# A change to a kernel

A Trainium2 kernel in Tile for eight cores. Each change is traced through the code before it is run; then its result is given, and at the end why.

## The inputs

From the reference program:

~~~python
D_MODEL = 1024
BATCH = 1
SEQ = 256
DEPTH = 2
N_HEADS = 16
HEAD_DIM = D_MODEL // N_HEADS
MOBA_BLOCK = 256
MOBA_TOPK = 3
Q_CHUNK = 32
ROPE_THETA = 10000.0
RWKV_HEAD = 64
RWKV_HEADS = D_MODEL // RWKV_HEAD
DECAY_LORA = 64
AAA_LORA = 64
GATE_LORA = 128
LNX_EPS = 64e-5
D_FF = ((8 * D_MODEL // 3 + 127) // 128) * 128
CONV_WIDTH = 3
N_MIXERS = 2
N_ATTN_LAYERS = (DEPTH + N_MIXERS - 1) // N_MIXERS
N_RWKV_LAYERS = DEPTH // N_MIXERS
RMS_EPS = 1e-6
kernel_name = 'moba_rwkv7_convffn_hybrid'
_first_inputs = setup_float32
_narrow_inputs = setup_float32
~~~

The reference program's inputs, by name, type and shape, before any split over the cores:

~~~text
x: bfloat16 [1, 256, 1024]
norm_mix: bfloat16 [2, 1024]
norm_ffn: bfloat16 [2, 1024]
norm_final: bfloat16 [1024]
attn_w_qkv: bfloat16 [1, 1024, 3072]
attn_w_o: bfloat16 [1, 1024, 1024]
rwkv_mu: bfloat16 [1, 6, 1024]
rwkv_w_rkv: bfloat16 [1, 3, 1024, 1024]
rwkv_w0: bfloat16 [1, 1024]
rwkv_w1: bfloat16 [1, 1024, 64]
rwkv_w2: bfloat16 [1, 64, 1024]
rwkv_a0: bfloat16 [1, 1024]
rwkv_a1: bfloat16 [1, 1024, 64]
rwkv_a2: bfloat16 [1, 64, 1024]
rwkv_g1: bfloat16 [1, 1024, 128]
rwkv_g2: bfloat16 [1, 128, 1024]
rwkv_k_k: bfloat16 [1, 1024]
rwkv_k_a: bfloat16 [1, 1024]
rwkv_r_k: bfloat16 [1, 16, 64]
rwkv_lnx_w: bfloat16 [1, 1024]
rwkv_lnx_b: bfloat16 [1, 1024]
rwkv_w_o: bfloat16 [1, 1024, 1024]
ffn_w_gate: bfloat16 [2, 1024, 2816]
ffn_w_up: bfloat16 [2, 1024, 2816]
ffn_conv_w: bfloat16 [2, 3, 2816]
ffn_conv_b: bfloat16 [2, 2816]
ffn_w_down: bfloat16 [2, 2816, 1024]
~~~

## The kernel

This version passes the check below.

~~~python
import contextlib
import itertools
import math
import ml_dtypes
import numpy as np
import concourse.bass as bass
from concourse import mybir
BF = mybir.dt.bfloat16
F32 = mybir.dt.float32
HF = mybir.dt.float16
I32 = mybir.dt.int32
ALU = mybir.AluOpType
ACTF = mybir.ActivationFunctionType
AX = mybir.AxisListType
CORES = ("core_a", "core_b", "hbm")
S, D, FL = 256, 1024, 352
KT = 8
MT = ((0, 128), (128, 128), (256, 96))
HS = 64.0
XS = 16.0
KAPPA = math.exp(-0.5)
def input_shard_spec():
    return {
        "attn_w_o": (None, None, CORES),
        "rwkv_w_rkv": (None, None, None, CORES),
        "rwkv_w0": (None, CORES),
        "rwkv_w2": (None, None, CORES),
        "rwkv_a0": (None, CORES),
        "rwkv_a2": (None, None, CORES),
        "rwkv_g2": (None, None, CORES),
        "rwkv_k_k": (None, CORES),
        "rwkv_k_a": (None, CORES),
        "rwkv_r_k": (None, CORES, None),
        "rwkv_lnx_w": (None, CORES),
        "rwkv_lnx_b": (None, CORES),
        "rwkv_w_o": (None, None, CORES),
        "ffn_w_gate": (None, None, CORES),
        "ffn_w_up": (None, None, CORES),
        "ffn_conv_w": (None, None, CORES),
        "ffn_conv_b": (None, CORES),
        "ffn_w_down": (None, None, CORES),
    }
def _constants():
    p = np.arange(128)
    d = p % 64
    inv = 1.0 / (10000.0 ** (np.arange(0, 64, 2, dtype=np.float32) / 64.0))
    ang = inv[d % 32][:, None] * np.arange(S, dtype=np.float32)[None, :]
    cos, sin = np.cos(ang), np.sin(ang)
    sign = np.where(d < 32, -1.0, 1.0)[:, None]
    rope = np.stack([cos, sign * sin], axis=1).astype(np.float16)
    eye = np.eye(128, dtype=np.float32)
    i, j = p[:, None], p[None, :]
    causal = np.where(j > i, np.float32(-1e30), np.float32(0.0))
    same64 = (i // 64) == (j // 64)
    j64, i64 = p[:, None] % 64, np.arange(64)[None, :]
    same16 = (j64 // 16) == (i64 // 16)
    e64 = (j64 == i64).astype(np.float32)
    cols = [
        eye,
        causal,
        same64.astype(np.float32),
        np.concatenate([(j64 < i64) & same16, (i64 < j64) & same16], axis=1).astype(np.float32),
        np.concatenate([(i64 < j64) & ~same16, e64 - 1.0 / 64], axis=1).astype(np.float32),
        np.concatenate([j64 < i64, j64 <= i64], axis=1).astype(np.float32),
        np.concatenate([e64, e64], axis=1),
    ]
    names = ["same64", "ul16", "locen", "mk", "eye64r"]
    return np.concatenate(cols, axis=1).astype(ml_dtypes.bfloat16), names, rope
def kernel(tc, ins, outs):
    nc = tc.nc
    out = outs[0]
    V, A, G, T = nc.vector, nc.scalar, nc.gpsimd, nc.tensor
    cb_np, cnames, rope_np = _constants()
    with tc.sbuf_pool(name="w", bufs=1) as W, tc.psum_pool(name="ps", bufs=8) as PS:
        _body(tc, nc, ins, out, W, PS, V, A, G, T, cb_np, cnames, rope_np)
def _body(tc, nc, ins, out, W, PS, V, A, G, T, cb_np, cnames, rope_np):
    stack = contextlib.ExitStack()
    pools = [W]
    def phase(name):
        stack.close()
        pools[0] = stack.enter_context(tc.sbuf_pool(name=name, bufs=1, reuse_waits="tile"))
    def sb(name, shape, dt=BF, tag=None):
        return pools[0].tile(list(shape), dt, name=name, tag=tag or name)
    def wsb(name, shape, dt=BF, tag=None):
        return W.tile(list(shape), dt, name=name, tag=tag or name)
    def ps(name, dt=F32):
        return PS.tile([128, 512 if dt == F32 else 1024], dt, name=name, tag="ps")
    def mm(o, l, r, start=True, stop=True):
        return T.matmul(o, l, r, start=start, stop=stop)
    def act(o, i, f=ACTF.Copy, **k):
        return A.activation(o, i, f, **k)
    groups = [list(range(8))]
    pid = nc.sync.partition_id()
    pid128 = pid * 128
    phase("attn")
    x_sb = sb("x_sb", [128, 2, D])
    nc.scalar.dma_start(out=x_sb[:, 0, :], in_=ins["x"][0, 0:128, :])
    nc.scalar.dma_start(out=x_sb[:, 1, :], in_=ins["x"][0, 128:256, :])
    cb_d = nc.inline_tensor(cb_np, name="cbf")
    rope_d = nc.inline_tensor(rope_np, name="ropef")
    eyeh = wsb("eyeh", [128, 128], HF)
    eyeb = wsb("eyeb", [128, 128])
    eyef = wsb("eyef_t", [128, 128], F32)
    nc.sync.dma_start(out=eyeb[:], in_=cb_d[:, 0:128])
    nmr = wsb("nmr", [8, 128])
    nc.sync.dma_start(out=nmr[:], in_=ins["norm_mix"][0:1, :].rearrange("l (j p) -> (l j) p", p=128))
    cbt = wsb("cbt", [128, len(cnames), 128])
    C = {n: cbt[:, k, :] for k, n in enumerate(cnames)}
    eye = eyeb[:]
    C2 = {n: C[n] for n in ("mk", "eye64r")}
    C2["mk"] = C2["mk"].rearrange("p (a t) -> p a t", a=2)
    C["u16"], C["l16"] = C["ul16"][:, 0:64], C["ul16"][:, 64:128]
    C["lo16"], C["cen"] = C["locen"][:, 0:64], C["locen"][:, 64:128]
    C["uin"], C["eye64"] = C["mk"][:, 64:128], C["eye64r"][:, 0:64]
    zc = wsb("zc", [128, 2, 128])
    wqkv = sb("wqkv", [128, 3, KT, 128])
    rope = sb("rope", [128, 2, S], HF)
    def load_qkv(n):
        nc.sync.dma_start(
            out=wqkv[:, n, :, :],
            in_=ins["attn_w_qkv"][0, :, bass.ds(pid128 + n * D, 128)].rearrange("(j p) c -> p j c", p=128))
    load_qkv(0)
    load_qkv(1)
    nc.sync.dma_start(out=rope[:], in_=rope_d[:, :, :])
    load_qkv(2)
    nc.sync.dma_start(out=zc[:, 1, :], in_=cb_d[:, 128:256])
    xs = sb("xs", [128, 2, 128])
    wo = [wsb("wo0", [128, KT, 128]), wsb("wo1", [128, KT, 128])]
    wg = [wsb(f"wg{l}", [128, KT, FL]) for l in range(2)]
    wu = [wsb(f"wu{l}", [128, KT, FL]) for l in range(2)]
    wd = [wsb(f"wd{l}", [128, 8, 3, 128]) for l in range(2)]
    wall = wsb("wall", [128, KT, 640])
    l2 = wsb("l2", [128, 128])
    g2 = wsb("g2", [128, 128])
    gfin = wsb("gfin", [128, 128])
    def ld(out, in_, after=None):
        i = nc.sync.dma_start(out=out, in_=in_)
        if after is not None:
            tc.add_manual_dep(i.ins, after.ins.name,
                              mybir.DependencyInfo(mybir.DependencyClass.Sync, mybir.DependencyReason.DATA),
                              reason="pace the loads")
    def load_cb(after=None):
        ld(cbt[:], cb_d[:, 256:].rearrange("p (n c) -> p n c", c=128), after)
    def load_gu(l, after=None):
        ld(wg[l][:], ins["ffn_w_gate"][l, :, :].rearrange("(j p) c -> p j c", p=128), after)
        ld(wu[l][:], ins["ffn_w_up"][l, :, :].rearrange("(j p) c -> p j c", p=128), after)
    def load_down(l, after=None, ms=(0, 1, 2)):
        dv = ins["ffn_w_down"][l, :, :].rearrange("(r f) c -> f r c", r=8)
        for m in ms:
            o, w = MT[m]
            ld(wd[l][0:w, :, m, :], dv[o:o + w, :, :], after)
    def load_rkv(ns, after=None):
        for n in ns:
            c = (256, 128, 384)[n]
            ld(wall[:, :, c:c + 128], ins["rwkv_w_rkv"][0, n, :, :].rearrange("(j p) c -> p j c", p=128), after)
    def load_lora(after=None):
        for nme, c, n in (("rwkv_w1", 0, 64), ("rwkv_a1", 64, 64)):
            ld(wall[:, :, c:c + n], ins[nme][0, :, :].rearrange("(j p) c -> p j c", p=128), after)
    def load_g1(after=None):
        ld(wall[:, :, 512:640], ins["rwkv_g1"][0, :, :].rearrange("(j p) c -> p j c", p=128), after)
    def load_wo1(after=None):
        ld(wo[1][:], ins["rwkv_w_o"][0, :, :].rearrange("(j p) c -> p j c", p=128), after)
        ld(gfin[:], ins["norm_final"][bass.ds(pid128, 128)].partition_broadcast(128), after)
    vec = wsb("vec", [96, 128])
    vec2 = wsb("vec2", [8, FL])
    gv = wsb("gv", [4, 128])
    V.memset(vec[:], 0.0)
    V.memset(gv[:], 0.0)
    NR = {}
    row = 0
    def vrow(name, ap, n):
        nonlocal row
        nc.gpsimd.dma_start(out=vec[row:row + n, :], in_=ap)
        NR[name] = row
        row += n
    vrow("mu", ins["rwkv_mu"][0, :, :].rearrange("l (j p) -> (l j) p", p=128), 48)
    for nme in ("rwkv_w0", "rwkv_a0", "rwkv_k_k", "rwkv_k_a", "rwkv_lnx_w", "rwkv_lnx_b"):
        vrow(nme, ins[nme][:, :], 1)
    vrow("rwkv_r_k", ins["rwkv_r_k"][:, :, :].rearrange("a h n -> a (h n)"), 1)
    nc.gpsimd.dma_start(out=vec2[0:6, :], in_=ins["ffn_conv_w"][:, :, :].rearrange("l c p -> (l c) p"))
    nc.gpsimd.dma_start(out=vec2[6:8, :], in_=ins["ffn_conv_b"][:, :])
    load_gu(0)
    ld(xs[:], ins["x"][0, :, bass.ds(pid128, 128)].rearrange("(i p) c -> p i c", p=128))
    ld(wo[0][:], ins["attn_w_o"][0, :, :].rearrange("(j p) c -> p j c", p=128))
    ld(gv[0:1, :], ins["norm_ffn"][0:1, bass.ds(pid128, 128)])
    ld(gv[1:2, :], ins["norm_mix"][1:2, bass.ds(pid128, 128)])
    ld(gv[2:3, :], ins["norm_ffn"][1:2, bass.ds(pid128, 128)])
    def load_mix(after):
        load_down(0, after)
        load_lora(after)
        load_rkv((1,), after)
        load_cb(after)
        ld(l2[0:64, :], ins["rwkv_w2"][0, :, :], after)
        ld(l2[64:128, :], ins["rwkv_a2"][0, :, :], after)
        ld(g2[:], ins["rwkv_g2"][0, :, :], after)
    e_attn = wsb("e_attn", [128, 2, 8, 128], HF)
    e_h = [wsb(f"e_h{k}", [128, 2, 8, 128], HF) for k in range(3)]
    e_ss = [wsb(f"e_ss{k}", [8, S]) for k in range(3)]
    e_act = [[wsb(f"e_act{l}_{m}", [128, 8, S], HF) for m in range(3)] for l in range(2)]
    e_z = wsb("e_z", [128, 2, 8, 128], HF)
    e_fin = wsb("e_fin", [128, 2, 8, 65], F32)
    shared = [e_attn, e_fin, e_z] + e_h + e_ss + e_act[0] + e_act[1]
    with tc.collective(replica_groups=groups, shared_outs=[t[:] for t in shared], sems=21) as cc:
        sems = list(cc.sems)
        stack2 = contextlib.ExitStack()
        stack2.enter_context(tc.manual_schedule(
            engines={mybir.EngineType.PE, mybir.EngineType.Activation, mybir.EngineType.DVE, mybir.EngineType.Pool}))
        def send(dst, src, pat):
            s = sems.pop(0)
            inc = cc.remote_dma_broadcast_einops(dst, src, remote_sem=s, repeat=pat)
            cc.wait_inc(s, inc, acquire=[dst])
        def ag(dst, src):
            send(dst, src, "R p f -> S p R f")
        cst = wsb("cst", [128, 4], F32)
        V.memset(cst[:, 2:3], math.log(XS))
        V.memset(cst[:, 0:1], 1e-6)
        V.memset(cst[:, 1:2], 64e-5)
        V.memset(cst[:, 3:4], math.log(HS))
        def rsqrt(o, i, eps, scale=1.0, post=None):
            act(o, i, ACTF.Ln, scale=scale, bias=cst[:, eps:eps + 1])
            if post is None:
                act(o, o, ACTF.Exp, scale=-0.5)
            else:
                act(o, o, ACTF.Exp, scale=-0.5, bias=post)
        A.preload_act_table_set("natural_log_exp_and_others")
        wcount = itertools.count()
        zt = wsb("zt", [128, S], HF)
        V.memset(zt[:], 0.0)
        def warm(n, w=S):
            p = ps(f"warm{next(wcount)}")
            return [mm(p[:, 0:w], zt[:, 0:128], zt[:, 0:w]) for _ in range(n)]
        warm(10)
        V.memset(zc[:, 0, :], 0.0)
        ones = wsb("ones", [8, 128])
        V.memset(ones[:], 1.0)
        onesd = wsb("onesd", [128, 1])
        V.memset(onesd[:], 1.0 / D)
        nmt = ps("nmt", BF)
        T.transpose(nmt[:, 0:8], nmr[:], eyeb[0:8, 0:8])
        nm0 = wsb("nm0", [128, 8], F32)
        V.tensor_scalar(out=nm0[:], in0=nmt[:, 0:8], scalar1=1.0 / XS, scalar2=None, op0=ALU.mult)
        V.tensor_copy(eyef[:], eyeb[:])
        V.tensor_copy(eyeh[:], eyeb[:])
        gsel = wsb("gsel", [128, 3], F32)
        vc = wsb("vc", [128, 96], F32)
        vc2 = wsb("vc2", [128, 24], F32)
        def columns():
            vt = ps("vt", BF)
            T.transpose(vt[:, 0:96], vec[:], eye[0:96, 0:96])
            V.tensor_copy(vc[:], vt[:, 0:96])
            vt2 = ps("vt2", BF)
            for m, (o, w) in enumerate(MT):
                T.transpose(vt2[0:w, 8 * m:8 * m + 8], vec2[:, o:o + w], eye[0:8, 0:8])
            V.tensor_copy(vc2[:, 0:16], vt2[:, 0:16])
            V.tensor_copy(vc2[0:96, 16:24], vt2[0:96, 16:24])
            pgv = ps("pgv", BF)
            T.transpose(pgv[:, 0:4], gv[:], eye[0:4, 0:4])
            V.tensor_scalar(out=gsel[:], in0=pgv[:, 0:3], scalar1=1.0 / HS, scalar2=None, op0=ALU.mult)
        def col(name, k=0, n=1, p=128):
            return vc[0:p, NR[name] + k:NR[name] + k + n]
        ss = sb("ss", [128, 2], F32)
        rs = sb("rs", [128, 2], F32)
        junk = sb("junk", [128, D])
        xT = sb("xT", [128, KT, S], HF)
        onesf = wsb("onesf", [128, S], F32)
        V.memset(onesf[:], 1.0)
        wrot = sb("wrot", [128, 2, KT, 128])
        x3 = [ps(f"xt{i}", BF)[:, :].rearrange("p (k t) -> p k t", t=128) for i in range(2)]
        def turn(i):
            for k in range(KT):
                T.transpose(x3[i][:, k, :], x_sb[:, i, k * 128:(k + 1) * 128], eyeb[:])
        def xin(i, k, n):
            V.tensor_tensor(out=xT[:, k:k + n, i * 128:(i + 1) * 128], in0=x3[i][:, k:k + n, :],
                            in1=nm0[:, k:k + n].unsqueeze(2).to_broadcast([128, n, 128]), op=ALU.mult)
        def rotate(n):
            V.tensor_copy(wrot[:, n, :, :].rearrange("p k (h x f) -> p (k h) x f", h=2, x=2),
                          wqkv[:, n, :, :].rearrange("p k (h x f) -> p (k h) x f", h=2, x=2)[:, :, ::-1, :])
        turn(0)
        warm(3)
        turn(1)
        xin(0, 0, 4)
        xin(0, 4, 4)
        for i in range(2):
            act(junk[:], x_sb[:, i, :], ACTF.Square, accum_out=ss[:, i:i + 1])
        rotate(0)
        xin(1, 0, 5)
        rsqrt(rs[:], ss[:], 0, scale=1.0 / D, post=cst[:, 2:3])
        for k in (5, 6, 7):
            act(xT[:, k, 128:256], x3[1][:, k, :], ACTF.Copy, scale=nm0[:, k:k + 1])
        rsb = sb("rsb", [128, 2, 128], F32)
        G.tensor_copy(rsb[:], rs[:].unsqueeze(2).to_broadcast([128, 2, 128]))
        prb = ps("prb")
        rpr = sb("rpr", [128, 2, S], F32)
        pq = [ps("pq0"), ps("pq1")]
        prt = [ps("prt0"), ps("prt1")]
        rt1 = sb("rt1", [128, 2, S], F32)
        rt2 = sb("rt2", [128, 2, S], F32)
        qr = sb("qr", [128, 2, S], HF)
        def qmm(p, w, i):
            for k in range(KT):
                mm(p[:, 128 * i:128 * i + 128], w[:, k, :], xT[:, k, 128 * i:128 * i + 128],
                   i == 0 and k == 0, i == 1 and k == KT - 1)
        def roped(n):
            sc_ = 0.125 if n == 0 else 1.0
            V.scalar_tensor_tensor(out=rt1[:, n, :], in0=pq[n][:, 0:S], scalar=sc_, in1=rpr[:, 0, :], op0=ALU.mult, op1=ALU.mult)
            V.scalar_tensor_tensor(out=rt2[:, n, :], in0=prt[n][:, 0:S], scalar=sc_, in1=rpr[:, 1, :], op0=ALU.mult, op1=ALU.mult)
            V.tensor_tensor(out=qr[:, n, :], in0=rt1[:, n, :], in1=rt2[:, n, :], op=ALU.add)
        warm(5)
        qmm(pq[0], wqkv[:, 0], 0)
        qmm(prt[0], wrot[:, 0], 0)
        qmm(pq[0], wqkv[:, 0], 1)
        qmm(prt[0], wrot[:, 0], 1)
        for i in range(2):
            mm(prb[:, i * 128:(i + 1) * 128], rsb[:, i, :], eyef[:])
        rotate(1)
        for j in range(2):
            V.tensor_tensor(out=rpr[:, j, :], in0=prb[:, 0:S], in1=rope[:, j, :], op=ALU.mult)
        roped(0)
        for w, p in ((wqkv, pq), (wrot, prt)):
            for k in range(KT):
                mm(p[1][:, 0:S], w[:, 1, k, :], xT[:, k, :], k == 0, k == KT - 1)
        roped(1)
        vv = sb("vv", [128, 2, 128], HF)
        for i in range(2):
            pv = ps(f"pv{i}")
            for k in range(KT):
                mm(pv[:, 0:128], xT[:, k, i * 128:(i + 1) * 128], wqkv[:, 2, k, :], k == 0, k == KT - 1)
            act(vv[:, i, :], pv[:, 0:128], ACTF.Copy, scale=rs[:, i:i + 1])
        nmx = sb("nmx", [128, 4], F32)
        sm = sb("sm", [128, 4], F32)
        rsm = sb("rsm", [128, 4], F32)
        pr, sc, dgn = {}, {}, {}
        order = [(0, 0), (0, 1), (1, 0), (1, 1)]
        for i, h in order:
            w, n = 128 * (i + 1), 2 * i + h
            sc[n] = ps(f"sc{n}")
            mm(sc[n][:, 0:w], eye, zc[:, 1 - i:2, :].rearrange("p a b -> p (a b)"), True, False)
        for i, h in order:
            w, n = 128 * (i + 1), 2 * i + h
            hp = slice(64 * h, 64 * h + 64)
            mm(sc[n][:, 0:w], qr[hp, 0, i * 128:(i + 1) * 128], qr[hp, 1, 0:w], False, True)
        def rowmax(n):
            w = 128 * (n // 2 + 1)
            V.tensor_reduce(out=nmx[:, n:n + 1], in_=sc[n][:, 0:w], axis=AX.X, op=ALU.max, negate=True)
            pr[n] = sb(f"pr{n}", [128, w], HF)
            act(pr[n][:], sc[n][:, 0:w], ACTF.Exp, bias=nmx[:, n:n + 1], accum_out=sm[:, n:n + 1])
        def diag(n, eng=V):
            V.reciprocal(rsm[:, n:n + 1], sm[:, n:n + 1])
            dgn[n] = sb(f"dgn{n}", [128, 128], HF)
            eng.tensor_scalar(out=dgn[n][:], in0=eyeh[:], scalar1=rsm[:, n:n + 1], scalar2=1.0, op0=ALU.mult, op1=ALU.mult)
        pt = [ps("pt0"), ps("pt1")]
        pT = [sb("pT0", [128, 2, 128], HF), sb("pT1", [128, 2, 2, 128], HF)]
        po = [ps("po0"), ps("po1")]
        aT = sb("aT", [128, 2, 128], HF)
        rowmax(0)
        rowmax(1)
        rowmax(2)
        diag(0)
        diag(1)
        rowmax(3)
        warm(7)
        for h in range(2):
            mm(pt[0][:, 128 * h:128 * h + 128], pr[h][:], dgn[h][:])
        act(pT[0][:], pt[0][:, 0:S].rearrange("p (h t) -> p h t", h=2))
        diag(2)
        warm(3)
        for h in range(2):
            hp = slice(64 * h, 64 * h + 64)
            mm(po[0][hp, 0:128], vv[:, 0, hp], pT[0][:, h, :])
        V.tensor_copy(aT[:, 0, :], po[0][:, 0:128])
        ag(e_attn[:, 0], aT[:, 0, :])
        diag(3)
        for h in range(2):
            for a in range(2):
                mm(pt[1][:, 256 * h + 128 * a:256 * h + 128 * a + 128], pr[2 + h][:, 128 * a:128 * a + 128], dgn[2 + h][:])
        for h, e in ((0, A), (1, V)):
            src = pt[1][:, 256 * h:256 * h + 256].rearrange("p (a t) -> p a t", a=2)
            if e is A:
                act(pT[1][:, h], src)
            else:
                V.tensor_copy(pT[1][:, h], src)
        warm(3)
        for h in range(2):
            hp = slice(64 * h, 64 * h + 64)
            mm(po[1][hp, 0:128], vv[:, 0, hp], pT[1][:, h, 0, :], True, False)
            mm(po[1][hp, 0:128], vv[:, 1, hp], pT[1][:, h, 1, :], False, True)
        V.tensor_copy(aT[:, 1, :], po[1][:, 0:128])
        ag(e_attn[:, 1], aT[:, 1, :])
        columns()
        hf = [wsb(f"hf{k}", [128, S], F32) for k in range(3)]
        def emit_h(k, ph, gcol, halves=None):
            hb = wsb(f"hb{k}", [128, 2, 128], HF, tag="hb")
            sq = wsb(f"sq{k}", [128, 2, 128], tag="sq")
            pss = None
            for i in range(2):
                if halves is not None:
                    halves(i)
                act(hb[:, i, :], ph[i][:, 0:128], ACTF.Copy, scale=gcol)
                ag(e_h[k][:, i], hb[:, i, :])
                act(sq[:, i, :], ph[i][:, 0:128], ACTF.Square)
                V.tensor_copy(hf[k][:, 128 * i:128 * i + 128], ph[i][:, 0:128])
            pss = ps(f"pss{k}")
            j = mm(pss[0:1, 0:S], onesd[:], sq[:].rearrange("p i t -> p (i t)"))
            ssb = wsb(f"ssb{k}", [1, S], tag="ssb")
            V.tensor_copy(ssb[:], pss[0:1, 0:S])
            send(e_ss[k][:], ssb[:], "R p f -> S (R p) f")
            return warm(9)[4]
        def rstd(k):
            prs = ps(f"prs{k}")
            mm(prs[:, 0:S], ones[:], e_ss[k][:])
            r = wsb(f"rstd{k}", [128, S], F32)
            rsqrt(r[:], prs[:, 0:S], 0, post=cst[:, 3:4])
            return r
        dgs = {}
        def conv_taps(l):
            dgs[l] = wsb(f"dgs{l}", [128, 3, 3, 128])
            for m, (o, w) in enumerate(MT):
                for c in range(3):
                    V.tensor_scalar(out=dgs[l][0:w, m, c, 0:w], in0=eye[0:w, 0:w],
                                    scalar1=vc2[0:w, 8 * m + 3 * l + c:8 * m + 3 * l + c + 1], scalar2=None, op0=ALU.mult)
        def ffn(l, resid, down):
            eh, hk = e_h[2 * l], 2 * l
            pg, pu, sl, gs = {}, {}, {}, {}
            r = None
            def part(p, wt, m, i):
                o, w = MT[m]
                for k in range(KT):
                    mm(p[0:w, 128 * i:128 * i + 128], wt[:, k, o:o + w], eh[:, i, k, :],
                       i == 0 and k == 0, i == 1 and k == KT - 1)
            def whole(p, wt, m):
                o, w = MT[m]
                for k in range(KT):
                    mm(p[0:w, 0:S].rearrange("p (i t) -> p i t", i=2), wt[:, k, o:o + w], eh[:, :, k, :], k == 0, k == KT - 1)
            def gate_out(m):
                o, w = MT[m]
                gs[m] = wsb(f"gs{l}{m}", [128, S + 2], HF, tag=f"gs{m}")
                V.memset(gs[m][:, 0:2], 0.0)
                V.tensor_tensor(out=gs[m][0:w, 2:S + 2], in0=pg[m][0:w, 0:S], in1=r[0:w, :], op=ALU.mult)
            def conv(m):
                o, w = MT[m]
                pc = ps(f"pc{l}{m}")
                for c in range(3):
                    mm(pc[0:w, 0:S], dgs[l][0:w, m, c, 0:w], gs[m][0:w, c:c + S], c == 0, c == 2)
                s0 = wsb(f"s0{l}{m}", [128, S], HF if m == 0 else F32, tag=f"s0{m}")
                act(s0[0:w, :], pc[0:w, 0:S], ACTF.Silu, bias=vc2[0:w, 8 * m + 6 + l:8 * m + 7 + l])
                if m == 0:
                    sl[m] = s0
                else:
                    sl[m] = wsb(f"sl{l}{m}", [128, S], F32, tag=f"sl{m}")
                    V.tensor_tensor(out=sl[m][0:w, :], in0=s0[0:w, :], in1=r[0:w, :], op=ALU.mult)
            def fin(m, src):
                o, w = MT[m]
                ab = wsb(f"ab{l}{m}", [128, S], HF, tag=f"ab{m}")
                V.tensor_tensor(out=ab[0:w, :], in0=src[0:w, 0:S], in1=sl[m][0:w, :], op=ALU.mult)
                ag(e_act[l][m][0:w, :, :], ab[0:w, :])
            pg[0], pu[0], pg[1] = ps(f"pg{l}0"), ps(f"pu{l}0"), ps(f"pg{l}1")
            part(pg[0], wg[l], 0, 0)
            part(pu[0], wu[l], 0, 0)
            part(pg[1], wg[l], 1, 0)
            part(pg[0], wg[l], 0, 1)
            r = rstd(hk)
            A.preload_act_table_set("silu_and_others")
            part(pu[0], wu[l], 0, 1)
            gate_out(0)
            part(pg[1], wg[l], 1, 1)
            pur = wsb(f"pur{l}", [128, S], HF, tag="pur")
            V.tensor_tensor(out=pur[:], in0=pu[0][:, 0:S], in1=r[:], op=ALU.mult)
            conv(0)
            gate_out(1)
            pg[2] = ps(f"pg{l}2")
            whole(pg[2], wg[l], 2)
            fin(0, pur)
            gate_out(2)
            conv(1)
            pu[1] = ps(f"pu{l}1")
            whole(pu[1], wu[l], 1)
            fin(1, pu[1])
            conv(2)
            pu[2] = ps(f"pu{l}2")
            whole(pu[2], wu[l], 2)
            A.preload_act_table_set("natural_log_exp_and_others")
            fin(2, pu[2])
            resid()
            for m in range(2):
                for c in range(8):
                    for i in range(2):
                        down(m, c, MT[m][1], i)
        wA = wall
        wB = wsb("wB", [128, KT, 640])
        BLK = {"k": (128, 128, 2), "w": (0, 64, 1), "a": (64, 64, 4), "r": (256, 128, 0), "g": (512, 128, 5), "v": (384, 128, 3)}
        def prep_mul(eng, b, k):
            c, n, mu = BLK[b]
            o, i, sc_ = wB[:, k, c:c + n], wall[:, k, c:c + n], col("mu", 8 * mu + k)
            if eng is A:
                act(o, i, ACTF.Copy, scale=sc_)
            elif eng is G:
                G.tensor_scalar(out=o, in0=i, scalar1=sc_, scalar2=1.0, op0=ALU.mult, op1=ALU.mult)
            else:
                V.tensor_scalar(out=o, in0=i, scalar1=sc_, scalar2=None, op0=ALU.mult)
        def prep_sub(b):
            c, n, mu = BLK[b]
            V.tensor_tensor(out=wA[:, :, c:c + n], in0=wall[:, :, c:c + n], in1=wB[:, :, c:c + n], op=ALU.subtract)
        def prep_block(b):
            for k in range(KT):
                prep_mul(V, b, k)
            prep_sub(b)
        hv = wsb("hv", [128, 4], F32)
        V.tensor_scalar(out=hv[:, 0:1], in0=col("rwkv_w0"), scalar1=0.5, scalar2=None, op0=ALU.mult)
        V.tensor_scalar(out=hv[:, 1:2], in0=col("rwkv_a0"), scalar1=0.5, scalar2=None, op0=ALU.mult)
        V.tensor_scalar(out=hv[:, 2:3], in0=col("rwkv_k_a"), scalar1=0.5, scalar2=None, op0=ALU.mult)
        V.tensor_scalar(out=hv[:, 3:4], in0=col("rwkv_k_a"), scalar1=-0.5, scalar2=1.0, op0=ALU.mult, op1=ALU.add)
        lnb2 = wsb("lnb2", [128, S], F32)
        G.tensor_copy(lnb2[:], col("rwkv_lnx_b").to_broadcast([128, S]))
        conv_taps(0)
        ph = [ps("ph00"), ps("ph01")]
        for i in range(2):
            mm(ph[i][:, 0:128], xs[:, i, :], eye, True, False)
        warm(8)
        def wo_part(l, ph, e):
            def run(i):
                for r in range(8):
                    mm(ph[i][:, 0:128], wo[l][:, r, :], e[:, i, r, :], False, r == 7)
            return run
        load_mix(emit_h(0, ph, gsel[:, 0:1], wo_part(0, ph, e_attn)))
        conv_taps(1)
        prep_block("w")
        ph1 = [ps("ph10"), ps("ph11")]
        def resid0():
            for i in range(2):
                mm(ph1[i][:, 0:128], eyef[:], hf[0][:, 128 * i:128 * i + 128], True, False)
        def down0(m, c, w, i):
            return mm(ph1[i][:, 0:128], wd[0][0:w, c, m, :], e_act[0][m][0:w, c, 128 * i:128 * i + 128],
                      False, m == 2 and c == 7)
        def last0(i):
            for c in range(8):
                down0(2, c, MT[2][1], i)
        ffn(0, resid0, down0)
        prep_block("a")
        prep_block("k")
        j = emit_h(1, ph1, gsel[:, 1:2], last0)
        load_rkv((0, 2), j)
        load_g1(j)
        load_wo1(j)
        load_gu(1, j)
        load_down(1, j)
        phase("rwkv")
        HP = (slice(0, 64), slice(64, 128))
        NC4 = range(4)
        def ch(ap):
            return ap.rearrange("p (c t) -> p c t", c=4)
        def bc4(m):
            return m.unsqueeze(1).to_broadcast([128, 4, 64])
        cs = sb("cs", [128, S + 1], F32)
        V.memset(cs[:, 0:1], 0.0)
        xn = sb("xn", [128, KT, S + 1], HF)
        V.memset(xn[:, :, 0:1], 0.0)
        r1 = rstd(1)
        warm(9)
        A.preload_act_table_set("exp_and_others")
        for k in range(KT):
            eng = G if k % 3 == 2 else V
            eng.tensor_tensor(out=xn[:, k, 1:S + 1].rearrange("p (i t) -> p i t", i=2), in0=e_h[1][:, :, k, :],
                              in1=r1[:].rearrange("p (i t) -> p i t", i=2), op=ALU.mult)
        def pmm(p, c, k):
            mm(p, wA[:, k, c:c + 128], xn[:, k, 1:S + 1], k == 0, False)
            return mm(p, wB[:, k, c:c + 128], xn[:, k, 0:S], False, k == KT - 1)
        def proj(name, c, between=None, at=4):
            p = ps(name)[:, 0:S]
            for k in range(KT):
                if k == at and between is not None:
                    between()
                i = pmm(p, c, k)
            return p, i
        for k in range(KT):
            prep_mul(V if k % 2 else A, "r", k)
        prep_sub("r")
        pk, _ = proj("pk", 128)
        ksq = sb("ksq", [128, S])
        act(ksq[:], pk, ACTF.Square, scale=col("rwkv_k_k"))
        kk = sb("kk", [128, S], F32)
        V.tensor_scalar(out=kk[:], in0=pk, scalar1=col("rwkv_k_k"), scalar2=None, op0=ALU.mult)
        pn = ps("pn")
        def norms():
            for i in range(2):
                mm(pn[:, 2 * i:2 * i + 2], ksq[:, 128 * i:128 * i + 128], C["same64"][:, 0:128:64])
        pl, _ = proj("pl", 0, norms, 3)
        nw = sb("nw", [128, 4, 4], F32)
        xh2, yy, tt_ = nw[:, 0, :], nw[:, 1, :], nw[:, 2, :]
        V.tensor_scalar(out=nw[:, 3, :], in0=pn[:, 0:4], scalar1=1e-24, scalar2=None, op0=ALU.max)
        V.tensor_scalar(out=tt_.bitcast(I32), in0=nw[:, 3, :].bitcast(I32), scalar1=0, scalar2=1,
                        op0=ALU.bitwise_not, op1=ALU.arith_shift_right)
        V.tensor_scalar(out=yy.bitcast(I32), in0=tt_.bitcast(I32), scalar1=float(0x5F3759DF), scalar2=None, op0=ALU.add)
        V.tensor_scalar(out=xh2, in0=nw[:, 3, :], scalar1=-0.5, scalar2=None, op0=ALU.mult)
        lo = sb("lo", [128, S], HF)
        for k in range(KT):
            if k == 6:
                act(lo[0:64, :], pl[0:64, :], ACTF.Tanh)
            prep_mul(A, "v", k)
        for it in range(2):
            V.tensor_tensor(out=tt_, in0=yy, in1=yy, op=ALU.mult)
            V.tensor_tensor(out=tt_, in0=tt_, in1=xh2, op=ALU.mult)
            V.scalar_tensor_tensor(out=yy, in0=tt_, scalar=1.5, in1=yy, op0=ALU.add, op1=ALU.mult)
        rnb = sb("rnb", [128, 4, 64], F32)
        G.tensor_copy(rnb[:], yy.unsqueeze(2).to_broadcast([128, 4, 64]))
        V.tensor_copy(lo[64:128, :], pl[64:128, :])
        prep_sub("v")
        pwa = ps("pwa")
        pal = ps("pal")
        def loras():
            mm(pwa[:, 0:S], l2[0:64, :], lo[0:64, :])
            mm(pal[:, 0:S], l2[64:128, :], lo[64:128, :])
        prn = ps("prn")
        def rnorm():
            for i in range(2):
                mm(prn[:, 128 * i:128 * i + 128], rnb[:, 2 * i:2 * i + 2, :].rearrange("p h k -> p (h k)"), eyef[:])
        pr_, _ = proj("pr", 256, loras, 5)
        rnorm()
        def gprep(ks):
            for k in ks:
                prep_mul(A, "g", k)
        th = sb("th", [128, 2, S], F32)
        act(th[:, 0, :], pwa[:, 0:S], ACTF.Tanh, scale=0.5, bias=hv[:, 0:1])
        act(th[:, 1, :], pal[:, 0:S], ACTF.Tanh, scale=0.5, bias=hv[:, 1:2])
        gprep((0, 1, 2))
        V.tensor_tensor_scan(out=cs[:, 1:S + 1], data0=onesf[:], data1=th[:, 0, :], initial=0.0, op0=ALU.add, op1=ALU.add)
        csm = sb("csm", [128, 4, 65], F32)
        mid = cs[:, 32:S:64].unsqueeze(2)
        V.tensor_tensor(out=csm[:, :, 0:64], in0=ch(cs[:, 0:S]), in1=mid.to_broadcast([128, 4, 64]), op=ALU.subtract)
        V.tensor_tensor(out=csm[:, :, 64:65], in0=cs[:, 64:S + 1:64].unsqueeze(2), in1=mid, op=ALU.subtract)
        dc = sb("dc", [128, 3], F32)
        V.tensor_tensor(out=dc[:], in0=cs[:, 96:S:64], in1=cs[:, 32:192:64], op=ALU.subtract)
        ee = sb("ee", [128, 4, 65], F32)
        ei = sb("ei", [128, 4, 64], F32)
        act(ei[:], csm[:, :, 1:65], ACTF.Exp, scale=0.5 * KAPPA)
        act(ee[:], csm[:], ACTF.Exp, scale=-0.5 * KAPPA)
        fst = sb("fst", [128, 3], F32)
        act(fst[:], dc[:], ACTF.Exp, scale=-0.5 * KAPPA)
        gprep((3, 4, 5))
        pv, _ = proj("pv_", 384)
        V.tensor_tensor(out=kk[:], in0=prn[:, 0:S], in1=kk[:], op=ALU.mult)
        bb = sb("bb", [128, S], F32)
        V.scalar_tensor_tensor(out=bb[:], in0=th[:, 1, :], scalar=1.0, in1=kk[:], op0=ALU.add, op1=ALU.mult)
        bt = sb("bt", [128, 4, 64])
        V.scalar_tensor_tensor(out=bt[:], in0=ch(bb[:]), scalar=0.5, in1=ei[:], op0=ALU.mult, op1=ALU.mult)
        AR = sb("AR", [128, 4, 2, 64])
        V.scalar_tensor_tensor(out=AR[:, :, 0, :], in0=ch(kk[:]), scalar=-1.0, in1=ee[:, :, 0:64], op0=ALU.mult, op1=ALU.mult)
        kf = sb("kf", [128, S], F32)
        G.tensor_scalar(out=kf[:], in0=th[:, 1, :], scalar1=hv[:, 2:3], scalar2=hv[:, 3:4], op0=ALU.mult, op1=ALU.add)
        k2 = sb("k2", [128, S], F32)
        V.tensor_tensor(out=k2[:], in0=pk, in1=kf[:], op=ALU.mult)
        kt = sb("kt", [128, 4, 64])
        G.tensor_tensor(out=kt[:], in0=ch(k2[:]), in1=ei[:], op=ALU.mult)
        vT = sb("vT", [128, S], HF)
        act(vT[:], pv)
        gprep((6, 7))
        def bmm(o, L, R, start=True, stop=True, cs_=NC4):
            for c in cs_:
                for h in HP:
                    mm(o(h, c), L[h, c, :], R[h, c, :], start is True or (start == 0 and c == cs_[0]),
                       stop is True or (stop == 0 and c == cs_[-1]))
        def bank(name):
            p = ps(name)
            return p, (lambda h, c: p[h, 64 * c:64 * c + 64])
        def pk4(name, dt=HF):
            return sb(name, [128, 4, 64], dt)
        def wide(p):
            return p[:, :].rearrange("p (c a t) -> p c a t", c=4, a=2)
        def flat(a):
            return a.rearrange("p c t -> p (c t)")
        def step(name, dst, L, R, eng, add=None):
            p, f = bank(name)
            if add is not None:
                mm(p[:, 0:S], eye, flat(add[:]), True, False)
            bmm(f, L, R, True if add is None else None, True if add is None else 0)
            if eng == "A":
                act(flat(dst[:]), p[:, 0:S])
            else:
                V.tensor_copy(flat(dst[:]), p[:, 0:S])
        gA, fA = bank("gA")
        bmm(fA, AR[:, :, 0, :], bt)
        gAT, fAT = bank("gAT")
        bmm(fAT, bt, AR[:, :, 0, :])
        AT, A0, AO, RB, E1 = pk4("AT"), pk4("A0"), pk4("AO"), pk4("RB"), pk4("E1")
        MK = sb("MK", [128, 4, 2, 64], HF)
        A2, A2t, A4, A4t, A8 = pk4("A2"), pk4("A2t"), pk4("A4"), pk4("A4t"), pk4("A8")
        E2, E4, DD, NN, NT, N2T = pk4("E2"), pk4("E4"), pk4("DD"), pk4("NN"), pk4("NT"), pk4("N2T")
        Z0, Z1, Z2, Z3 = pk4("Z0"), pk4("Z1"), pk4("Z2"), pk4("Z3")
        W1, W2, W3 = pk4("W1", BF), pk4("W2", BF), pk4("W3", BF)
        V.tensor_tensor(out=A0[:], in0=ch(gA[:, 0:S]), in1=bc4(C["l16"][:, 0:64]), op=ALU.mult)
        V.tensor_tensor(out=AT[:], in0=ch(gAT[:, 0:S]), in1=bc4(C["u16"][:, 0:64]), op=ALU.mult)
        V.tensor_tensor(out=AR[:, :, 1, :], in0=ch(pr_), in1=ee[:, :, 1:65], op=ALU.mult)
        G.tensor_tensor(out=E1[:], in0=AT[:], in1=bc4(C["eye64"][:, 0:64]), op=ALU.add)
        pvt, fvt = bank("pvt")
        for c in NC4:
            for h in HP:
                mm(fvt(h, c), vT[h, 64 * c:64 * c + 64], C["cen"][h, 0:64])
        Vc = pk4("Vc")
        act(Vc[:], ch(pvt[:, 0:S]))
        step("pA2", A2, AT, A0, "V")
        step("pA2t", A2t, A0, AT, "A")
        prep_sub("g")
        ptr = ps("ptr", BF)
        for n, src in enumerate((AR[:, :, 0, :], bt, kt)):
            for c in range(4 if n == 0 else 3):
                for h in HP:
                    q = (0, 4, 7)[n] + c
                    T.transpose(ptr[h, 64 * q:64 * q + 64], src[h, c, :], eye[h, h])
        step("pA4", A4, A2t, A2, "V")
        step("pA4t", A4t, A2, A2t, "A")
        pgl = ps("pgl")[:, 0:S]
        pmm(pgl, 512, 0)
        step("pE2", E2, A2, E1, "V", add=E1)
        V.tensor_tensor(out=AO[:], in0=ch(gA[:, 0:S]), in1=bc4(C["lo16"][:, 0:64]), op=ALU.mult)
        bp = sb("bp", [128, S], HF)
        V.scalar_tensor_tensor(out=bp[:], in0=pr_, scalar=col("rwkv_r_k"), in1=k2[:], op0=ALU.mult, op1=ALU.mult)
        gK, _ = bank("gK")
        for c in NC4:
            for h in HP:
                mm(gK[h, 128 * c:128 * c + 128], kt[h, c, :], AR[h, c, :, :].rearrange("p a t -> p (a t)"))
        step("pA8", A8, A4t, A4, "A")
        pmm(pgl, 512, 1)
        step("pE4", E4, A4, E2, "V", add=E2)
        tok = sb("tok", [128, 10, 64])
        act(tok[:].rearrange("p a b -> p (a b)"), ptr[:, 0:640])
        V.tensor_tensor(out=MK[:], in0=wide(gK), in1=C2["mk"].unsqueeze(1).to_broadcast([128, 4, 2, 64]), op=ALU.mult)
        gR, fR = bank("gR")
        bmm(fR, bt, AR[:, :, 1, :])
        Bk, Kk = tok[:, 4:7, :], tok[:, 7:10, :]
        for k in range(2, 4):
            pmm(pgl, 512, k)
        step("pDD", DD, A8, E4, "V", add=E4)
        V.tensor_tensor(out=RB[:], in0=ch(gR[:, 0:S]), in1=bc4(C["uin"][:, 0:64]), op=ALU.mult)
        step("pZ0", Z0, MK[:, :, 0, :], Vc, "A")
        for k in range(4, 6):
            pmm(pgl, 512, k)
        step("pNT", NT, AO, DD, "V")
        step("pNN", NN, DD, AO, "A")
        step("pW1", W1, DD, tok[:, 0:4, :], "A")
        step("pZ1", Z1, DD, Z0, "V")
        for k in range(6, KT):
            pmm(pgl, 512, k)
        pbo = ps("pbo")
        mm(pbo[:, 0:S], C["same64"], bp[:])
        step("pN2T", N2T, NN, NT, "V")
        step("pW2", W2, NT, W1, "A", add=W1)
        step("pZ2", Z2, NT, Z1, "V", add=Z1)
        bon = sb("bon", [128, S], F32)
        V.tensor_tensor(out=bon[:], in0=pbo[:, 0:S], in1=vT[:], op=ALU.mult)
        gl = sb("gl", [128, S], F32)
        glb = sb("glb", [128, S], HF)
        act(gl[:], pgl, ACTF.Tanh, scale=0.5)
        G.tensor_tensor(out=bon[:], in0=bon[:], in1=lnb2[:], op=ALU.add)
        G.tensor_scalar(out=glb[:], in0=gl[:], scalar1=0.5, scalar2=0.5, op0=ALU.mult, op1=ALU.add)
        warm(2)
        step("pW3", W3, N2T, W2, "A", add=W2)
        pS = [ps(f"pS{c}") for c in range(3)]
        for c in range(3):
            for h in HP:
                mm(pS[c][h, 0:64], Kk[h, c, :], Vc[h, c, :], True, False)
        step("pZ3", Z3, N2T, Z2, "V", add=Z2)
        pgt = ps("pgt")
        mm(pgt[:, 0:S], g2[:], glb[:])
        gt = sb("gt", [128, S], F32)
        bg = sb("bg", [128, S], F32)
        pph = ps("pph")
        mm(pph[:, 0:128], eye, C2["eye64r"], True, False)
        for c in (1, 2):
            for h in HP:
                mm(pph[h, 64 * c - 64:64 * c], W3[h, c, :], Bk[h, c, :], False, c == 2)
        Ph = sb("Ph", [128, 2, 64])
        act(flat(Ph[:]), pph[:, 0:128])
        S1 = [pk4(f"S{c}", BF)[:, 0, :] for c in range(1, 4)]
        for c in range(3):
            for h in HP:
                mm(pS[c][h, 0:64], Bk[h, c, :], Z3[h, c, :], False, c == 0)
            if c == 0:
                V.tensor_scalar(out=S1[0], in0=pS[0][:, 0:64], scalar1=fst[:, 0:1], scalar2=None, op0=ALU.mult)
        pQ, fQ = bank("pQ")
        mm(ch(pQ[:, 0:S]), eye, AR[:, :, 1, :], True, False)
        bmm(fQ, W3, RB, None, 0, cs_=(1, 2, 3))
        Q = pk4("Q", BF)
        act(Q[:, 1:4, :], ch(pQ[:, 0:S])[:, 1:4, :])
        act(gt[:], pgt[:, 0:S])
        G.tensor_tensor(out=bg[:], in0=bon[:], in1=gt[:], op=ALU.mult)
        A.preload_act_table_set("natural_log_exp_and_others")
        z = sb("z", [128, 2, 128], HF)
        pya = [ps("py0"), ps("py1")]
        def fy(h, c):
            return pya[c // 2][h, 64 * (c % 2):64 * (c % 2) + 64]
        for i in range(2):
            cc2 = (2 * i, 2 * i + 1)
            bmm(fy, Vc, MK[:, :, 1, :], 0, None, cs_=cc2)
            bmm(fy, Z3, RB, None, None, cs_=cc2)
        def state(c):
            for h in HP:
                mm(pS[c][h, 0:64], Ph[h, c - 1, :], S1[c - 1][h, :], False, True)
            V.tensor_scalar(out=S1[c], in0=pS[c][:, 0:64], scalar1=fst[:, c:c + 1], scalar2=None, op0=ALU.mult)
        def readout(c):
            for h in HP:
                mm(fy(h, c), S1[c - 1][h, :], Q[h, c, :], False, c % 2 == 1)
        ysq, rv, yw = sb("ysq", [128, 2, 128]), sb("rv", [128, 2, 128], F32), sb("yw", [128, 2, 128], F32)
        pva = [ps("pva0"), ps("pva1")]
        def norm_sq(i):
            act(ysq[:, i, :], pya[i][:, 0:128], ACTF.Square)
            warm(3)
            mm(pva[i][:, 0:128], C["same64"], ysq[:, i, :])
        def norm_in(i):
            V.scalar_tensor_tensor(out=yw[:, i, :], in0=pya[i][:, 0:128], scalar=col("rwkv_lnx_w"),
                                   in1=gt[:, 128 * i:128 * i + 128], op0=ALU.mult, op1=ALU.mult)
        def norm_out(i):
            rsqrt(rv[:, i, :], pva[i][:, 0:128], 1, scale=1.0 / 64)
            V.tensor_tensor(out=yw[:, i, :], in0=yw[:, i, :], in1=rv[:, i, :], op=ALU.mult)
            V.tensor_tensor(out=z[:, i, :], in0=yw[:, i, :], in1=bg[:, 128 * i:128 * i + 128], op=ALU.add)
            ag(e_z[:, i], z[:, i, :])
        state(1)
        readout(1)
        norm_sq(0)
        state(2)
        readout(2)
        readout(3)
        norm_in(0)
        norm_out(0)
        norm_sq(1)
        norm_in(1)
        warm(6)
        norm_out(1)
        ph2 = [ps("ph20"), ps("ph21")]
        for i in range(2):
            mm(ph2[i][:, 0:128], eyef[:], hf[1][:, 128 * i:128 * i + 128], True, False)
        warm(4)
        emit_h(2, ph2, gsel[:, 2:3], wo_part(1, ph2, e_z))
        pf = [ps("pf0"), ps("pf1")]
        def resid1():
            for i in range(2):
                mm(pf[i][:, 0:128], hf[2][:, i * 128:(i + 1) * 128], eyef[:], True, False)
        def down1(m, c, w, i):
            mm(pf[i][:, 0:128], e_act[1][m][0:w, c, i * 128:(i + 1) * 128], wd[1][0:w, c, m, :], False, m == 2 and c == 7)
        ffn(1, resid1, down1)
        fb = wsb("fb", [128, 2, 65], F32)
        fj = wsb("fj", [128, 128])
        for i in range(2):
            for c in range(8):
                down1(2, c, MT[2][1], i)
            V.tensor_tensor(out=fb[:, i, 0:64].bitcast(BF), in0=pf[i][:, 0:128], in1=gfin[:], op=ALU.mult)
            act(fj[:], pf[i][:, 0:128], ACTF.Square, accum_out=fb[:, i, 64:65])
            send(e_fin[:, i], fb[:, i, :], "R p f -> S p R f")
        fss = wsb("fss", [128, 2], F32)
        ob = wsb("ob", [128, 2, D])
        for i in range(2):
            V.tensor_reduce(out=fss[:, i:i + 1], in_=e_fin[:, i, :, 64:65], axis=AX.XY, op=ALU.add)
            rsqrt(fss[:, i:i + 1], fss[:, i:i + 1], 0, scale=1.0 / D)
            V.tensor_scalar(out=ob[:, i, :].rearrange("p (r f) -> p r f", r=8), in0=e_fin[:, i, :, 0:64].bitcast(BF),
                            scalar1=fss[:, i:i + 1], scalar2=None, op0=ALU.mult)
            nc.sync.dma_start(out=out[0, i * 128:(i + 1) * 128, :], in_=ob[:, i, :])
        stack2.close()
        stack.close()
~~~

## The check

Each version is built for the chip and then run in the instruction-level simulator with its race detector on. The run must end, and the outputs must be finite and agree with the reference within bounds. A version can fail by a data race, a semaphore race, a deadlock, NaN or inf, wrong values, a read of memory that it has not written, or a refusal by the build. The simulator fills memory that was never written with NaN and refuses most reads of bytes that still belong to an earlier tile. Tile gives a tile its slot at its first write; tiles of one tag take their slots in the order in which the code first writes them, while other ready work may be reordered; a deadlock over slots is found when the kernel is built.

## Change 1, to the kernel above

~~~diff
--- before.py
+++ after.py
@@ -186,8 +186,8 @@
     ld(gv[1:2, :], ins["norm_mix"][1:2, bass.ds(pid128, 128)])
     ld(gv[2:3, :], ins["norm_ffn"][1:2, bass.ds(pid128, 128)])
     def load_mix(after):
+        load_lora(after)
         load_down(0, after)
-        load_lora(after)
         load_rkv((1,), after)
         load_cb(after)
         ld(l2[0:64, :], ins["rwkv_w2"][0, :, :], after)
@@ -265,10 +265,10 @@
         onesf = wsb("onesf", [128, S], F32)
         V.memset(onesf[:], 1.0)
         wrot = sb("wrot", [128, 2, KT, 128])
-        x3 = [ps(f"xt{i}", BF)[:, :].rearrange("p (k t) -> p k t", t=128) for i in range(2)]
+        x3 = [ps(f"xt{i}", BF)[:, :].rearrange("p (k t) -> p k t", t=128) for i in range(3)]
         def turn(i):
             for k in range(KT):
-                T.transpose(x3[i][:, k, :], x_sb[:, i, k * 128:(k + 1) * 128], eyeb[:])
+                T.transpose(x3[2 if i == 1 and k > 4 else i][:, k, :], x_sb[:, i, k * 128:(k + 1) * 128], eyeb[:])
         def xin(i, k, n):
             V.tensor_tensor(out=xT[:, k:k + n, i * 128:(i + 1) * 128], in0=x3[i][:, k:k + n, :],
                             in1=nm0[:, k:k + n].unsqueeze(2).to_broadcast([128, n, 128]), op=ALU.mult)
@@ -286,15 +286,15 @@
         xin(1, 0, 5)
         rsqrt(rs[:], ss[:], 0, scale=1.0 / D, post=cst[:, 2:3])
         for k in (5, 6, 7):
-            act(xT[:, k, 128:256], x3[1][:, k, :], ACTF.Copy, scale=nm0[:, k:k + 1])
+            act(xT[:, k, 128:256], x3[2][:, k, :], ACTF.Copy, scale=nm0[:, k:k + 1])
         rsb = sb("rsb", [128, 2, 128], F32)
         G.tensor_copy(rsb[:], rs[:].unsqueeze(2).to_broadcast([128, 2, 128]))
         prb = ps("prb")
         rpr = sb("rpr", [128, 2, S], F32)
         pq = [ps("pq0"), ps("pq1")]
         prt = [ps("prt0"), ps("prt1")]
-        rt1 = sb("rt1", [128, 2, S], F32)
-        rt2 = sb("rt2", [128, 2, S], F32)
+        rt1 = sb("rt1", [128, 2, S], HF)
+        rt2 = sb("rt2", [128, 2, S], HF)
         qr = sb("qr", [128, 2, S], HF)
         def qmm(p, w, i):
             for k in range(KT):
@@ -309,9 +309,9 @@
         qmm(pq[0], wqkv[:, 0], 0)
         qmm(prt[0], wrot[:, 0], 0)
         qmm(pq[0], wqkv[:, 0], 1)
-        qmm(prt[0], wrot[:, 0], 1)
         for i in range(2):
             mm(prb[:, i * 128:(i + 1) * 128], rsb[:, i, :], eyef[:])
+        qmm(prt[0], wrot[:, 0], 1)
         rotate(1)
         for j in range(2):
             V.tensor_tensor(out=rpr[:, j, :], in0=prb[:, 0:S], in1=rope[:, j, :], op=ALU.mult)
@@ -348,7 +348,7 @@
             V.reciprocal(rsm[:, n:n + 1], sm[:, n:n + 1])
             dgn[n] = sb(f"dgn{n}", [128, 128], HF)
             eng.tensor_scalar(out=dgn[n][:], in0=eyeh[:], scalar1=rsm[:, n:n + 1], scalar2=1.0, op0=ALU.mult, op1=ALU.mult)
-        pt = [ps("pt0"), ps("pt1")]
+        pt = [ps("pt0"), ps("pt10"), ps("pt11")]
         pT = [sb("pT0", [128, 2, 128], HF), sb("pT1", [128, 2, 2, 128], HF)]
         po = [ps("po0"), ps("po1")]
         aT = sb("aT", [128, 2, 128], HF)
@@ -358,28 +358,28 @@
         diag(0)
         diag(1)
         rowmax(3)
-        warm(7)
+        warm(8)
         for h in range(2):
             mm(pt[0][:, 128 * h:128 * h + 128], pr[h][:], dgn[h][:])
-        act(pT[0][:], pt[0][:, 0:S].rearrange("p (h t) -> p h t", h=2))
+        V.tensor_copy(pT[0][:], pt[0][:, 0:S].rearrange("p (h t) -> p h t", h=2))
         diag(2)
         warm(3)
         for h in range(2):
             hp = slice(64 * h, 64 * h + 64)
             mm(po[0][hp, 0:128], vv[:, 0, hp], pT[0][:, h, :])
-        V.tensor_copy(aT[:, 0, :], po[0][:, 0:128])
+        act(aT[:, 0, :], po[0][:, 0:128])
         ag(e_attn[:, 0], aT[:, 0, :])
         diag(3)
         for h in range(2):
             for a in range(2):
-                mm(pt[1][:, 256 * h + 128 * a:256 * h + 128 * a + 128], pr[2 + h][:, 128 * a:128 * a + 128], dgn[2 + h][:])
-        for h, e in ((0, A), (1, V)):
-            src = pt[1][:, 256 * h:256 * h + 256].rearrange("p (a t) -> p a t", a=2)
-            if e is A:
+                mm(pt[1 + h][:, 128 * a:128 * a + 128], pr[2 + h][:, 128 * a:128 * a + 128], dgn[2 + h][:])
+            src = pt[1 + h][:, 0:256].rearrange("p (a t) -> p a t", a=2)
+            if h == 0:
                 act(pT[1][:, h], src)
+                warm(1)
             else:
                 V.tensor_copy(pT[1][:, h], src)
-        warm(3)
+                warm(2)
         for h in range(2):
             hp = slice(64 * h, 64 * h + 64)
             mm(po[1][hp, 0:128], vv[:, 0, hp], pT[1][:, h, 0, :], True, False)
@@ -391,7 +391,6 @@
         def emit_h(k, ph, gcol, halves=None):
             hb = wsb(f"hb{k}", [128, 2, 128], HF, tag="hb")
             sq = wsb(f"sq{k}", [128, 2, 128], tag="sq")
-            pss = None
             for i in range(2):
                 if halves is not None:
                     halves(i)
@@ -399,12 +398,12 @@
                 ag(e_h[k][:, i], hb[:, i, :])
                 act(sq[:, i, :], ph[i][:, 0:128], ACTF.Square)
                 V.tensor_copy(hf[k][:, 128 * i:128 * i + 128], ph[i][:, 0:128])
+            warm(4)
             pss = ps(f"pss{k}")
-            j = mm(pss[0:1, 0:S], onesd[:], sq[:].rearrange("p i t -> p (i t)"))
+            mm(pss[0:1, 0:S], onesd[:], sq[:].rearrange("p i t -> p (i t)"))
             ssb = wsb(f"ssb{k}", [1, S], tag="ssb")
             V.tensor_copy(ssb[:], pss[0:1, 0:S])
             send(e_ss[k][:], ssb[:], "R p f -> S (R p) f")
-            return warm(9)[4]
         def rstd(k):
             prs = ps(f"prs{k}")
             mm(prs[:, 0:S], ones[:], e_ss[k][:])
@@ -418,15 +417,16 @@
                 for c in range(3):
                     V.tensor_scalar(out=dgs[l][0:w, m, c, 0:w], in0=eye[0:w, 0:w],
                                     scalar1=vc2[0:w, 8 * m + 3 * l + c:8 * m + 3 * l + c + 1], scalar2=None, op0=ALU.mult)
-        def ffn(l, resid, down):
+        def ffn(l, resid, down, hook=None):
             eh, hk = e_h[2 * l], 2 * l
             pg, pu, sl, gs = {}, {}, {}, {}
             r = None
             def part(p, wt, m, i):
                 o, w = MT[m]
                 for k in range(KT):
-                    mm(p[0:w, 128 * i:128 * i + 128], wt[:, k, o:o + w], eh[:, i, k, :],
-                       i == 0 and k == 0, i == 1 and k == KT - 1)
+                    j = mm(p[0:w, 128 * i:128 * i + 128], wt[:, k, o:o + w], eh[:, i, k, :],
+                           i == 0 and k == 0, i == 1 and k == KT - 1)
+                return j
             def whole(p, wt, m):
                 o, w = MT[m]
                 for k in range(KT):
@@ -454,7 +454,9 @@
                 V.tensor_tensor(out=ab[0:w, :], in0=src[0:w, 0:S], in1=sl[m][0:w, :], op=ALU.mult)
                 ag(e_act[l][m][0:w, :, :], ab[0:w, :])
             pg[0], pu[0], pg[1] = ps(f"pg{l}0"), ps(f"pu{l}0"), ps(f"pg{l}1")
-            part(pg[0], wg[l], 0, 0)
+            j = part(pg[0], wg[l], 0, 0)
+            if hook is not None:
+                hook(j)
             part(pu[0], wu[l], 0, 0)
             part(pg[1], wg[l], 1, 0)
             part(pg[0], wg[l], 0, 1)
@@ -497,9 +499,9 @@
                 G.tensor_scalar(out=o, in0=i, scalar1=sc_, scalar2=1.0, op0=ALU.mult, op1=ALU.mult)
             else:
                 V.tensor_scalar(out=o, in0=i, scalar1=sc_, scalar2=None, op0=ALU.mult)
-        def prep_sub(b):
+        def prep_sub(b, eng=V):
             c, n, mu = BLK[b]
-            V.tensor_tensor(out=wA[:, :, c:c + n], in0=wall[:, :, c:c + n], in1=wB[:, :, c:c + n], op=ALU.subtract)
+            eng.tensor_tensor(out=wA[:, :, c:c + n], in0=wall[:, :, c:c + n], in1=wB[:, :, c:c + n], op=ALU.subtract)
         def prep_block(b):
             for k in range(KT):
                 prep_mul(V, b, k)
@@ -521,9 +523,10 @@
                 for r in range(8):
                     mm(ph[i][:, 0:128], wo[l][:, r, :], e[:, i, r, :], False, r == 7)
             return run
-        load_mix(emit_h(0, ph, gsel[:, 0:1], wo_part(0, ph, e_attn)))
+        emit_h(0, ph, gsel[:, 0:1], wo_part(0, ph, e_attn))
         conv_taps(1)
-        prep_block("w")
+        for k in range(KT):
+            prep_mul(G, "w", k)
         ph1 = [ps("ph10"), ps("ph11")]
         def resid0():
             for i in range(2):
@@ -534,10 +537,15 @@
         def last0(i):
             for c in range(8):
                 down0(2, c, MT[2][1], i)
-        ffn(0, resid0, down0)
-        prep_block("a")
-        prep_block("k")
-        j = emit_h(1, ph1, gsel[:, 1:2], last0)
+        ffn(0, resid0, down0, load_mix)
+        for k in range(KT):
+            prep_mul(V, "a", k)
+            prep_mul(A, "k", k)
+        prep_sub("w")
+        prep_sub("a")
+        prep_sub("k")
+        emit_h(1, ph1, gsel[:, 1:2], last0)
+        j = warm(9)[4]
         load_rkv((0, 2), j)
         load_g1(j)
         load_wo1(j)
~~~

### Trace

1. The diff, hunk by hunk.
- `load_mix`: `load_lora(after)` moves ahead of `load_down(0, after)`. It touches `wall[:, :, 0:128]` and `wd[0]`.
- `x3` gets a third PSUM tile `xt2`. For i == 1, transposes with k > 4 write `x3[2]`, and the activations for k = 5, 6, 7 read it.
- `rt1` and `rt2` go from F32 to HF.
- The `prb` matmuls move ahead of the second half of `qmm(prt[0], ...)`.
- `pt[1]` (512 columns) splits into `pt10` and `pt11`. One warm count changes from 7 to 8, and `warm(3)` becomes `warm(1)` and `warm(2)`. The `pT[0]` copy moves to V and the `aT[:, 0, :]` copy to A.
- `emit_h` loses its returned warm matmul and gets `warm(4)` before `pss`.
- `part` returns its last matmul, and `ffn` gets `hook`, called with it.
- `prep_sub` gets `eng=V`.
- The `load_mix(emit_h(...))` line becomes `emit_h(...)`, and `prep_block("w")` becomes eight `prep_mul(G, "w", k)`.
- `ffn(0, ..., load_mix)` now issues the loads. Block a (V), block k (A) and three `prep_sub` calls follow, and `j = warm(9)[4]` is taken after `emit_h(1, ...)`.

2. Third transpose tile: is every slice read also written? `turn(1)` writes `x3[1]` for k = 0..4 and `x3[2]` for k = 5, 6, 7. `xin(1, 0, 5)` reads `x3[1][:, 0:5]`, and the three activations read `x3[2][:, 5]`, `[:, 6]` and `[:, 7]`. The index sets match. `turn(0)` uses `x3[0]` throughout. V on `xt1` and A on `xt2` are now in separate banks, which lessens bank sharing. Each tile is one 2 KiB bank of the eight. Live around here are `xt0`, `xt1`, `xt2` and a warm bank, then `pq0`, `prt0` and `prb`: at most seven long-lived, and the `xt` tiles retire once their readers finish. No slot cycle appears.

3. HF `rt1` and `rt2`: legal? They are SBUF outputs of V, so the PSUM rule about 4-byte writes does not apply. The values are normalised q and k products, with 0.125 on q, and sit far below the fp16 maximum. `qr` was already HF, so the added rounding is about one more step of 2^-11. Closed on range.

4. `prb` earlier: could T wait on something that waits on T? `prb` needs `rsb` (G), which needs `rs` (A), which needs `ss` and `x_sb`. None of these depends on `prt[0]`'s second half. The first writes run `pq0`, `prt0`, `prb`, as before. `prt[0]`'s accumulation is in its own bank, so the start flag of `prb` clears nothing of it; the Trainium skill's page on PSUM confines the clear to the bank and quadrants written. This closes.

5. Split `pt`: for h = 0, a = 0, 1 writes `pt[1][:, 0:128]` and `[:, 128:256]`, and `src` reads 0:256. For h = 1 the same happens in `pt[2]`. Both are written in full before the copies. `pT[0]` is written by V from PSUM into SBUF HF, and `aT` by A from `po[0]`; both are legal reads of PSUM. `ag(e_attn[:, 0], ...)` follows the write of `aT[:, 0, :]` in code. The warm tiles use their own names. No fault here.

6. `emit_h` without a return value: is anything still using it? The first call now discards the value. The second is followed by `j = warm(9)[4]`, a matmul instruction in a list of nine. In `ffn`, `j = part(...)` is the k = 7 matmul, and `hook(j)` passes it as `after`, whose `after.ins.name` is used. The types agree.

7. Who writes `wall` before block w is read? `wall = wsb("wall", [128, KT, 640])` only names the tile. Its writers are `load_rkv`, `load_lora` and `load_g1`, plus `prep_sub`, which writes through `wA = wall`. `load_lora` writes columns 0:64 from `rwkv_w1` and 64:128 from `rwkv_a1`, and it is reached only through `load_mix`.

8. The calls in code order around the change:
- `emit_h(0, ph, ...)`: touches `hb`, `sq`, `hf`, `pss` and `ssb`, not `wall`.
- `conv_taps(1)`: touches `dgs[1]`, `eye` and `vc2`.
- `for k in range(KT): prep_mul(G, "w", k)`.
- `ffn(0, resid0, down0, load_mix)`, where `hook(j)` first runs `load_mix`.

For k = 0, `BLK["w"]` is (0, 64, 1), so `i` is `wall[:, 0, 0:64]`, `o` is `wB[:, 0, 0:64]`, and `sc_` is `col("mu", 8)`. For k = 4 it reads `wall[:, 4, 0:64]`, and for k = 7 `wall[:, 7, 0:64]`. Before the change `load_mix(emit_h(...))` stood above `prep_block("w")`, so the load preceded the read; now the read precedes it by code position.

9. Could the scheduler still place the load first? Dependencies are derived from the access history as instructions are traced. When G's read is traced, `wall` has no prior access, so no read-after-write edge exists. When `load_lora` is traced afterwards, its write of the same bytes gets a write-after-read edge behind G's eight reads. In addition the load waits on the matmul `j` of `part(pg[0], wg[0], 0, 0)`. So the edge points the wrong way: the DMA is held until G has read. G itself needs only `vc` and `wB`'s slot, and Pool is under `manual_schedule`, hence in code order. No cycle forms, since G waits on nothing from the load.

10. What bytes does G see? `W` is a pool entered at the start with `bufs=1`, and `wall` has its own tag, so no earlier tile fed those bytes with w1. The first touch of `wall` is a read. Tile gives a tile its slot at its first write, and this read comes before any. The bytes were never written by this kernel, so even an accepted read brings NaN into `wB[:, k, 0:64]`. `prep_sub("w")` would then carry NaN into `wA`, and `pl` through the tanh to the output. The unwritten read comes before either effect.

11. Remaining places. Blocks a and k are read after `ffn(0, ...)`, hence after `load_lora` and `load_rkv((1,))` in code; these are ordered. `prep_mul(A, "k", k)` is a Copy with a [128, 1] scale, legal on A. The new `G.tensor_scalar` for w has SBUF operands only. `cbt`, `l2` and `g2` are first read in the rwkv phase, after the hook. `wd[0]` is read by `down` at the end of `ffn`, after the hook too.

12. Weighing. The other rearrangements close on matching indices, separate banks or legal operands. The Pool reads of `wall[:, k, 0:64]` precede every write of that tile on every schedule, because the write is ordered behind them. The forecast is a read of memory never written; NaN would only be its later consequence, and a refusal by the build over the slotless tile is the lesser alternative.

Verdict before the run: it reads memory that it has not written, or goes out of bounds (chance of passing: 3 in 100).

### Result

The version read memory that it had not written, or went out of bounds.

~~~text
concourse.bass_interp.WorkerFailure: Worker process crashed during simulation: 1 (exit code 1), 3 (exit code 1), 4 (exit code 1), 5 (exit code 1), 6 (exit code 1), 8 (exit code 1)
Worker 1 raised RuntimeError: Attempt to read data for sbuf tensor wall_132 (id: 24) accessed memory that's uninitialized
(The other workers' errors are in this exception's `raised`, and on stderr.)
~~~

## Trying a fix

Steps 8 to 10 found it. `wall_132` (id: 24) in worker 1's message is the tile `wall`, read by `prep_mul(G, "w", k)` before the hook runs `load_lora`. Those reads have to follow `ffn(0, resid0, down0, load_mix)`, beside blocks a and k.

~~~diff
--- before.py
+++ after.py
@@ -526,6 +526,4 @@
         emit_h(0, ph, gsel[:, 0:1], wo_part(0, ph, e_attn))
         conv_taps(1)
-        for k in range(KT):
-            prep_mul(G, "w", k)
         ph1 = [ps("ph10"), ps("ph11")]
         def resid0():
@@ -540,4 +538,5 @@
         ffn(0, resid0, down0, load_mix)
         for k in range(KT):
+            prep_mul(G, "w", k)
             prep_mul(V, "a", k)
             prep_mul(A, "k", k)
~~~

With the load traced first, Pool's eight reads of columns 0:64 gain a read-after-write edge on `load_lora`, and `prep_sub("w")` still follows them. Block w stays on Pool and the loads stay on the hook. The loads wait only on a matmul that needs nothing from these reads, so no cycle appears. PSUM order is unchanged. What remains is a later fault that the early stop hid, such as fp16 rounding in `rt1`. Chance of passing: 88 in 100.

The patched version passed the check.

The run confirms that tracing block w's reads after `load_lora` is enough for the simulator; the patched version was not run on a chip. The patch cures the fault and keeps block w on Pool, but gives up the scaling's place ahead of `ffn` in code order. Following all of `ffn` is not required: any place after `hook(j)` runs and before `prep_sub("w")` would also order the reads behind the load. The other hunks passed together, none tested alone.

## Why change 1 failed

Tile orders accesses as they are traced: a read waits only for writes traced before it, and a DMA that is traced later and writes the same bytes is held behind the read. Before the change, `load_mix(emit_h(...))` stood above `prep_block("w")`, so the reads waited for the load.

A chip would be harmed too (not run): the program's order has G multiply whatever those SBUF bytes held, and `prep_sub("w")` then subtracts that product from the loaded weights, so both weight halves of the decay projection are wrong.

The trace in hindsight. The forecast was right; steps 8 and 9 decided it.

Step 12 is too broad in "every write of that tile": step 9 derives an edge only for the load of the same bytes, columns 0:64, and gives none that holds the loads of the other columns of `wall` behind these reads. The narrower claim, about the bytes that G reads, is enough for the forecast. The message settles step 12's doubt about a build refusal: the build went through, and workers stopped in simulation. The patched version's pass shows that the other hunks, the third `xt` tile, HF `rt1` and `rt2`, and the split `pt` among them, hold together in the simulator.

To carry over. When a call that issues loads moves into a callback, find where the callback runs and check that every reader of the loaded bytes is traced after that point, since Tile orders a read only behind writes already traced.
